# A change to a kernel

A Trainium2 kernel in raw Bass. Each change is traced through the code before it is run; then its result is given, and at the end why.

## The inputs

From the reference program:

~~~python
D_MODEL = 1024
BATCH = 1
SEQ = 512
DEPTH = 2
GRID_W = 64
CTX_LEN = 256
HEAD_DIM = 64
D_MIX = D_MODEL
W_SC = D_MIX // 4
W_CF = D_MIX // 4
W_GA = D_MIX // 4
W_WA = D_MIX - W_SC - W_CF - W_GA
N_HEADS_GA = W_GA // HEAD_DIM
N_KV_GA = N_HEADS_GA // 2
N_HEADS_WA = W_WA // HEAD_DIM
N_KV_WA = N_HEADS_WA // 2
SC_WIDTH = 3
CF_WIDTH = 31
WINDOW = 128
BLOCK = 128
ROPE_THETA = 10000.0
N_GROUPS = 4
N_PER_GROUP = 8
N_EXPERTS = N_GROUPS * N_PER_GROUP
TOP_K = 2
D_EXPERT = D_MODEL // 2
MOE_BLOCK = 128
NORM_EPS = 1e-6
NEG = -1e30
PROJ_SIZES = (W_SC, W_SC, W_SC, 2 * W_CF,
              W_GA, N_KV_GA * HEAD_DIM, N_KV_GA * HEAD_DIM,
              W_WA, N_KV_WA * HEAD_DIM, N_KV_WA * HEAD_DIM)
D_IN = sum(PROJ_SIZES)
kernel_name = 'hybrid_head_group_flow_block'
_drawn_inputs = setup_inputs
def setup_inputs(seed: int = 0) -> dict:
    key = jax.random.key(seed)
    ks = iter(jax.random.split(key, 27))
    L, D = DEPTH, D_MODEL
    def nrm(shape, scale):
        return jax.random.normal(next(ks), shape, jnp.float32) * scale
    def gain(shape):
        return 1.0 + nrm(shape, 0.05)
    return {
        'x': nrm((BATCH, SEQ, D), 1.0),
        'c': nrm((BATCH, D), 1.0),
        'ctx': nrm((BATCH, CTX_LEN, D), 1.0),
        'c_ctx': nrm((D,), 1.0),
        'mod_w': nrm((L, D, 6 * D), 0.5 * D ** -0.5),
        'mod_b': nrm((L, 6 * D), 0.02),
        'norm1_g': gain((L, D)),
        'norm2_g': gain((L, D)),
        'w_in': nrm((L, D, D_IN), D ** -0.5),
        'conv_a_w': nrm((L, SC_WIDTH, W_SC), SC_WIDTH ** -0.5),
        'conv_b_w': nrm((L, CF_WIDTH, W_CF), CF_WIDTH ** -0.5),
        'conv_b_b': nrm((L, W_CF), 0.02),
        'ln_b_g': gain((L, W_CF)),
        'ln_b_b': nrm((L, W_CF), 0.02),
        'qn_c_g': gain((L, HEAD_DIM)),
        'kn_c_g': gain((L, HEAD_DIM)),
        'qn_d_g': gain((L, HEAD_DIM)),
        'kn_d_g': gain((L, HEAD_DIM)),
        'sink_d': nrm((L, N_HEADS_WA), 0.5),
        'w_out': nrm((L, D_MIX, D), D_MIX ** -0.5),
        'rg_w': nrm((L, D, N_GROUPS), D ** -0.5),
        'rg_b': nrm((L, N_GROUPS), 0.01),
        're_w': nrm((L, D, N_EXPERTS), D ** -0.5),
        're_b': nrm((L, N_EXPERTS), 0.01),
        'e_gate': nrm((L, N_EXPERTS, D, D_EXPERT), D ** -0.5),
        'e_up': nrm((L, N_EXPERTS, D, D_EXPERT), D ** -0.5),
        'e_down': nrm((L, N_EXPERTS, D_EXPERT, D), D_EXPERT ** -0.5),
    }
def setup_inputs(seed=0):
    import zlib
    import numpy as np
    out = dict(_drawn_inputs(seed))
    spreads = {}
    factors = {'ctx': 2.824,
     'conv_b_b': 7.803,
     'ln_b_g': 5.269,
     'ln_b_b': 8.0,
     'qn_c_g': 8.0,
     'kn_c_g': 8.0,
     'qn_d_g': 8.0,
     'kn_d_g': 8.0,
     'sink_d': 8.0,
     'rg_b': 52.759,
     're_b': 6.211}
    for name, (base, spread) in spreads.items():
        noise = np.random.default_rng([zlib.crc32(name.encode()), seed]).standard_normal(out[name].shape)
        drawn = base * np.exp(spread * noise) if base else spread * noise
        out[name] = __import__('jax').numpy.asarray(drawn.astype(out[name].dtype))
    for name, factor in factors.items():
        out[name] = (out[name] * factor).astype(out[name].dtype)
    return out
~~~

## The kernel

This version passes the check below. Parts that the changes do not touch are left out, as marked.

~~~python
from contextlib import ExitStack
import concourse.bass as bass
from concourse import mybir
F32 = mybir.dt.float32
I32 = mybir.dt.int32
U32 = mybir.dt.uint32
ACT = mybir.ActivationFunctionType
ALU = mybir.AluOpType
AX = mybir.AxisListType
P = 128
D = 1024
KD = D // P
S = 512
C = 256
DEPTH = 2
XT, CT = S // P, C // P
NT = XT + CT
TOK = S + C
HD = 64
SCALE = HD ** -0.5
W_SC, W_CF, TAPS_A, TAPS_B = 256, 256, 3, 31
NG, NPG = 4, 8
NE = NG * NPG
DE = 512
B = 64
MAXB = NE + 2 * TOK // B
# ... lines 27 to 33 left out
for _name, _width in (("ident", P), ("ones", P), ("before", P), ("mask_prev", P), ("mask_next", P),
                      ("cos", XT * HD), ("sin", XT * HD), ("slot", 2 * B), ("limit", 2 * TOK // B // 2),
                      ("token", NT), ("slot_row", 1), ("half", 1), ("select", 2), ("eps", 1)):
    CONST[_name] = (_at, _width)
    _at += _width
# ... lines 39 to 45 stand in the diff
N_SMALL = _at
N_ROW = 4 * HD + 4 + NG + NE
SLOTS = 6
SLOT = 4096
QKV_UNITS = 2 * NT
QKV_AHEAD = 2
CONV_ORDER = (6, 7, 8, 9, 0, 1, 2, 3, 4, 5)
def steps_before_attention(layer):
# ... lines 54 to 57 left out
    mod = [("mod", n) for n in range(12 * DEPTH)]
    steps, mod = mod[:MOD_FIRST], mod[MOD_FIRST:]
    for n, step in enumerate(conv + qkv):
        beside = 2 if n == 9 else 0 if n in (14, 15, 21) else 1
        steps += [step, *mod[:beside]]
# ... lines 63 to 68 stand in the diff
    if kind == "mod":
        return "mod", n // 12, n % 12 * 512, 512
    if kind == "conv":
        first = 768 if n >= 6 else 512 if n >= 4 else 0
# ... lines 73 to 77 left out
        if chunk_of(layer, step) not in chunks:
            chunks.append(chunk_of(layer, step))
    return chunks + [("w_out", layer, c * 512, 512) for c in range(2)]
CHUNKS = [chunks_before_experts(layer) for layer in range(DEPTH)]
KINDS = ("gate", "up", "down")
HELD = 3
# ... lines 84 to 94 left out
    return sum(EXPERTS_AT[third] for kind, third in PIECES if piece_slot(layer, kind, third) == slot)
def chunk_turn(layer, j):
    slot = chunk_slot(layer, j)
    before = sum(chunks_in(m, slot) + pieces_in(m, slot) for m in range(layer))
# ... lines 99 to 102 left out
def hybrid_flow_block(nc, x, ctx_tokens, conditions, consts, smalls, rows, w_mod, w_in, w_out, w_router,
                      e_gate, e_up, e_down, out):
    stack = ExitStack()
    with stack:
        def sb(name, shape, dt=F32):
            return stack.enter_context(nc.sbuf_tensor(name, shape, dt))
        def sem(name):
            return stack.enter_context(nc.semaphore(name))
        def sems(name):
# ... lines 112 to 117 stand in the diff
        r2 = sb("r2", [P, 6144])
        r3 = sb("r3", [P, 6144])
        const = sb("const", [P, N_CONST])
        small = sb("small", [P, DEPTH, N_SMALL])
# ... lines 122 to 128 stand in the diff
        ln_rstd = sb("ln_rstd", [P, NT])
        qk_sum = sb("qk_sum", [P, 8])
        qk_std = sb("qk_std", [P, 8])
        qk_rstd = sb("qk_rstd", [P, 8])
# ... lines 133 to 135 left out
        nsink = sb("nsink", [P, DEPTH, 4])
        router_w = sb("router_w", [P, KD, NG + NE])
        h1T = r1[:, :].rearrange("p (i k t) -> p i k t", i=NT, k=KD)
        prob = r1[:, 0:1536].rearrange("p (b n) -> p b n", b=2)
# ... lines 140 to 146 stand in the diff
        square = r2[:, 3072:3072 + 1536].rearrange("p (i t) -> p i t", i=2)
        qk = r2[:, 4704:5088]
        qk_tmp = r2[:, 5088:5472]
        late_slots = [r2[:, 0:SLOT], r1[:, 0:SLOT], r3[:, 0:SLOT]]
# ... lines 151 to 156 left out
        xn = r3[:, :].rearrange("p (i n) -> p i n", i=NT)
        v_tok = r3[:, 0:1536].rearrange("p (i n) -> p i n", i=NT)
        qT = r3[:, 1536:4608].rearrange("p (i t) -> p i t", i=4)
        kT = r3[:, 4608:6144].rearrange("p (i t) -> p i t", i=2)
# ... lines 161 to 167 stand in the diff
        g2_block = r1[:, 5120:5632]
        y_pair = [v.rearrange("p (c n) -> p c n", c=2) for v in (
            r1[:, 0:2048], r1[:, 2048:4096], r2[:, 0:2048], r2[:, 2048:4096], r2[:, 4096:6144], r3[:, 4096:6144])]
        def part(first, *dims):
# ... lines 172 to 183 left out
        def sml(layer, name):
            a, n = SMALL[name]
            return small[:, layer, a:a + n]
        ident, ones = cst("ident"), cst("ones")
# ... lines 188 to 194 left out
        ps = stack.enter_context(nc.psum_tensor("ps", [P, 8, 512], F32))
        ps_flat = ps[:, :, :].rearrange("p b n -> p (b n)")
# ... lines 197 to 203 left out
        mod_rows, mod_turned, mod_ready = sem("mod_rows"), sem("mod_turned"), sem("mod_ready")
        xn_ready = sem("xn_ready")
        rms_std = sems("rms_std")
        h1_psum, h1_act, h1_vec = sem("h1_psum"), sem("h1_act"), sem("h1_vec")
        conv_psum, conv_act, conv_mul = sems("conv_psum"), sem("conv_act"), sem("conv_mul")
        pads_ready = sem("pads_ready")
        qkv_psum, qk_square, qk_sums, qk_stds = sem("qkv_psum"), sem("qk_square"), sem("qk_sums"), sem("qk_stds")
        qk_scaled, qk_ready, qkT_psum, qkT_ready = sem("qk_scaled"), sem("qk_ready"), sem("qkT_psum"), sem("qkT_ready")
        conv_done, ln_psum, ln_centred, ln_sq = sems("conv_done"), sem("ln_psum"), sem("ln_centred"), sem("ln_sq")
        ln_stds, ln_rstds, ln_done = sems("ln_stds"), sems("ln_rstds"), sems("ln_done")
# ... lines 214 to 220 stand in the diff
        router_in = sem("router_in")
        route_exp = sems("route_exp")
        chosen, rank_psum, onehots, list_psum, route_done = (sems("chosen"), sems("rank_psum"), sems("onehots"),
                                                             sems("list_psum"), sems("route_done"))
        idx_copied, gathered, scattered = sems("idx_copied"), sems("gathered"), sems("scattered")
        gate_psum, up_psum, silu_ready, hid_ready = sems("gate_psum"), sems("up_psum"), sems("silu_ready"), sems("hid_ready")
        xgT_psum, xgT_ready, hidT_psum, hidT_ready = sems("xgT_psum"), sems("xgT_ready"), sems("hidT_psum"), sems("hidT_ready")
        hidT_second = sems("hidT_second")
        y_psum, y_ready = sems("y_psum"), sems("y_ready")
        y_loaded = [sem(f"y_loaded_tile{i}_") for i in range(NT)]
# ... lines 231 to 235 left out
        def tiles_of(layer):
            return NT if layer == 0 else XT
        def streams_of(layer):
            return [(0, 0, S), (1, S, C)][:2 if layer == 0 else 1]
# ... lines 240 to 247 left out
        def units_of(layer):
            return [(i, g, kv, r) for i in range(tiles_of(layer)) for g in range(2) for kv in range(2) for r in range(2)]
# ... lines 250 to 253 left out
        TAPS_EARLY = 24
# ... lines 255 to 267 stand in the diff
        def mod_bank(n):
            return 5 + n % 2 if n < MOD_CONV else 0
        def turned_bank(n):
            return 7 if n < MOD_CONV else 1
# ... lines 272 to 279 left out
        def _(sp):
# ... lines 281 to 300 left out
            def load_piece(layer, kind, third, e):
                src = experts_of[kind][layer, bass.ds(e, 1), :, :].rearrange("o p n -> p (o n)")
                slot = piece_slot(layer, kind, third)
                sp.dma_start(slot_ap(slot), src).then_inc(slot_in[slot], 16)
            def reload(layer, third, e):
                end = blocks_up_to(e - HELD)
                sp.wait_ge(gate_psum[layer], end)
                load_piece(layer, "gate", third, e)
                sp.wait_ge(up_psum[layer], end)
# ... lines 310 to 315 stand in the diff
                n_chunks = len(CHUNKS[layer])
                for j in range(n_chunks):
                    if j >= SLOTS:
                        sp.wait_ge(*used(layer, j - SLOTS))
                    elif layer:
                        kind, third = PIECES[j]
                        if kind == "gate":
                            end = blocks_up_to(NE // HELD * HELD + third)
                        sp.wait_ge({"gate": gate_psum, "up": up_psum, "down": y_psum}[kind][layer - 1], end)
# ... lines 325 to 329 left out
                for n, (kind, third) in enumerate(PIECES):
                    if n < SLOTS:
                        sp.wait_ge(*used(layer, n_chunks + n - SLOTS))
                    elif n == SLOTS:
                        sp.wait_ge(out_psum[layer], 2 * tiles)
                    elif n == SLOTS + 1:
                        sp.wait_ge(logit_psum[layer], tiles)
                        sp.wait_ge(h2_stored[layer], 16 * tiles)
                    else:
# ... lines 339 to 344 stand in the diff
                for third in range(NE % HELD):
                    reload(layer, third, NE // HELD * HELD + third)
        @block.tensor
        def _(pe):
            def wait_chunk(layer, j):
                pe.wait_ge(slot_in[chunk_slot(layer, j)], 16 * chunk_turn(layer, j))
            def mod_sums(n):
                wait_chunk(0, chunk_index(0, ("mod", n)))
                if n >= 2:
                    pe.wait_ge(mod_rows, n - 1 if n <= MOD_CONV else n)
                w = chunk_ap(0, chunk_index(0, ("mod", n)))
                for k in range(2):
                    for g in range(4):
                        mm = pe.matmul(ps[32 * g:32 * g + 32, mod_bank(n), :], cond[:, 2 * g + k, :], w[:, 2 * g + k, :],
                                       start=(k == 0), stop=(k == 1), tile_position=(0, 32 * g))
                mm.then_inc(mod_psum[n // 12], 1)
# ... lines 361 to 367 stand in the diff
            def h1_transposes(layer, first, end):
                for i in range(first, end):
# ... lines 370 to 373 left out
                    for k in range(KD):
                        at = i % 2 * 1024 + k * P
                        mm = pe.transpose(ps_flat[:, at:at + P], xn[:, i, k * P:(k + 1) * P], ident)
                    mm.then_inc(h1_psum, 1)
# ... lines 378 to 382 left out
            def conv_projection(layer, ct):
# ... lines 384 to 395 left out
                for j, t0, tn in streams_of(layer):
                    for k in range(KD):
                        if layer == 0 and at == 0 and j == 0:
                            h1_slice_ready(k)
                        mm = pe.matmul(ps[:, (ct % 2) * 2 + j, 0:tn], w[:, k, col:col + P],
                                       h1T[:, t0 // P:(t0 + tn) // P, k, :], start=(k == 0), stop=(k == KD - 1))
                mm.then_inc(conv_psum[layer], 1)
            def qk_transposes(layer, u):
                i = u % NT
                pe.wait_ge(qk_ready, QKV_UNITS * layer + u + 1)
                if u >= 2:
# ... lines 407 to 413 stand in the diff
            def qkv_projection(layer, u):
# ... lines 415 to 421 left out
                if u >= 2:
                    pe.wait_ge(qk_scaled, QKV_UNITS * layer + u - 1)
# ... lines 424 to 488 left out
            def weigh(layer, pair, unit):
# ... lines 490 to 496 left out
                for n, t in enumerate(tiles):
                    at = 512 - w + n * P
                    for r in range(2):
                        mm = pe.matmul(ps[r * HD:(r + 1) * HD, 6 + pair % 2, 0:P],
# ... lines 501 to 504 left out
                pe.transpose(ps[:, 6 + pair % 2, P:2 * P], inverse[:, pair % 2, :], ident).then_inc(o_psum[layer], 1)
            def attention(layer):
                units = units_of(layer)
                pe.wait_ge(qkT_ready, QKV_UNITS * layer + NT)
# ... lines 509 to 516 stand in the diff
                for u, unit in enumerate(units):
                    attend(layer, u, unit, last_pT)
                    if u + 2 < len(units):
                        scores(layer, u + 2, units[u + 2])
                    if u % 2:
                        weigh(layer, u // 2, unit)
# ... lines 523 to 539 stand in the diff
                    pe.wait_ge(h2T_ready[layer], i)
                for k in range(KD):
                    mm = pe.transpose(ps_flat[:, 2048 + k * P:2048 + (k + 1) * P], h2_tok[:, i % 2, k * P:(k + 1) * P], ident)
                mm.then_inc(h2T_psum[layer], 1)
            def logits(layer, i):
# ... lines 545 to 547 left out
                for k in range(KD):
                    mm = pe.matmul(ps[:, 6 if i < early_tiles(layer) else 7, i * 36:(i + 1) * 36], h2T[:, i % 2, k, :], router_w[:, k, :],
                                   start=(k == 0), stop=(k == KD - 1))
# ... lines 551 to 560 stand in the diff
                    if i == 0:
                        wait_chunk(layer, n0 + c)
# ... lines 563 to 566 left out
                    w = chunk_ap(layer, n0 + c)
                    for k in range(8):
# ... lines 569 to 579 stand in the diff
                        logits(layer, i - 2)
                logits(layer, tiles - 2)
                h2_transposes(layer, tiles - 1)
                logits(layer, tiles - 1)
            def ranks(layer):
                tiles = tiles_of(layer)
# ... lines 586 to 657 left out
            for layer in range(DEPTH):
                turned = None
                started = False
                for kind, n in steps_before_attention(layer):
# ... lines 662 to 672 left out
                    if kind == "qkv":
                        if layer and n < QKV_AHEAD:
                            h1_transposes(layer, 2 * n, 2 * n + 2)
                        qkv_projection(layer, n)
                        if n in (LN_MEAN, LN_VAR):
# ... lines 678 to 684 stand in the diff
                        if 1 <= n < MOD_FIRST:
                            h1_transposes(0, 2 * n - 2, 2 * n)
                        if n == MOD_CONV:
                            pe.wait_ge(conv_act, 8 * layer + 8)
                            pe.wait_ge(conv_mul, 2 * layer + 2)
                        mod_sums(n)
                        turned = n
# ... lines 692 to 701 stand in the diff
        @block.vector
        def _(ve):
            steps = [0]
            def own(ins):
                steps[0] += 1
# ... lines 707 to 725 stand in the diff
                settle()
                nc.vector.tensor_scalar(xn[:, i, :], xres[:, i, :], rstd[:, i:i + 1], None,
                                        ALU.mult).then_inc(xn_ready, 1)
            def modulate(layer, i):
                ve.wait_ge(h1_psum, NT * layer + i + 1)
                j = 0 if i < XT else 1
                for k in range(KD // 2, KD):
                    at = i % 2 * 1024 + k * P
                    ins = nc.vector.tensor_scalar(h1T[:, i, k, :], ps_flat[:, at:at + P], amp[:, j, k:k + 1],
                                                  mod[:, layer, k, j:j + 1], ALU.mult, ALU.add)
                ins.then_inc(h1_vec, 1)
            def turn_half(i):
                ve.wait_ge(h1_psum, i + 1)
                at = i % 2 * 1024 + 512
                nc.vector.tensor_copy(h1T[:, i, KD // 2:KD, :].rearrange("p k t -> p (k t)"),
                                      ps_flat[:, at:at + 512]).then_inc(h1_vec, 1)
            def tokens_in(layer):
                if layer == 0:
# ... lines 744 to 746 left out
                            turn_half(i - 3)
                    for i in range(NT - 3, NT):
# ... lines 749 to 755 stand in the diff
                        for j, a, b in ((0, 0, XT), (1, XT, NT)):
                            ins = nc.vector.tensor_scalar(h1T[:, a:b, k, :], h1T[:, a:b, k, :], amp[:, j, k:k + 1],
# ... lines 758 to 765 stand in the diff
                    if n - 1 == 4:
# ... lines 767 to 920 left out
            def unit_sum(layer, u, unit):
# ... lines 922 to 929 left out
                nc.vector.reciprocal(inverse[:, u // 2 % 2, u % 2 * HD:(u % 2 + 1) * HD],
                                     total.to_broadcast([P, HD])).then_inc(inv_ready[layer], 1)
            def pair_out(layer, pair, unit):
                i, group, kv, _ = unit
                ve.wait_ge(o_psum[layer], pair + 1)
                own(nc.vector.tensor_copy(inv_rows[:, :], ps[:, 6 + pair % 2, P:2 * P]))
                settle()
                nc.vector.tensor_tensor(catT[:, 4 + 2 * group + kv, i * P:(i + 1) * P], ps[:, 6 + pair % 2, 0:P],
# ... lines 938 to 944 stand in the diff
                    if u % 2 == 0 and u:
                        pair_out(layer, u // 2 - 1, units[u - 1])
                pair_out(layer, len(units) // 2 - 1, units[-1])
            def residual(layer, u):
                tiles = tiles_of(layer)
                c, i = divmod(u, tiles)
# ... lines 951 to 957 stand in the diff
                nc.vector.tensor_tensor(scratch[:, u % 2, :], ps[:, u % 2, :], g1_b[:, j, cols], ALU.mult).then_inc(out_read[layer], 1)
                ve.wait_ge(out_read[layer], u + 1)
                nc.vector.tensor_tensor(xres[:, i, cols], xres[:, i, cols], scratch[:, u % 2, :], ALU.add).then_inc(x_mid[layer], 1)
            def norm2(layer, i):
# ... lines 962 to 968 stand in the diff
                    ve.wait_ge(h2T_psum[layer], i - 1)
                    ve.wait_ge(h2_stored[layer], 16 * (i - 1))
                own(nc.vector.scalar_tensor_tensor(out=h2_tok[:, i % 2, :], in0=xres[:, i, :], scalar=rstd[:, i:i + 1],
                                                   in1=amp2_b[:, j, :], op0=ALU.mult, op1=ALU.mult))
                settle()
                nc.vector.tensor_tensor(h2_tok[:, i % 2, :], h2_tok[:, i % 2, :], sh2_b[:, j, :],
                                        ALU.add).then_inc(h2_ready[layer], 1)
# ... lines 976 to 1129 left out
            def experts(layer):
# ... lines 1131 to 1145 left out
                def weighted(q):
                    if layer == 0:
                        nc.vector.tensor_copy(qk_sum[:, 0:1], list_context[:, bass.ds(q, 1)]).then_inc(g2_ready[layer], 1)
                        ve.wait_ge(g2_ready[layer], 2 * q + 1)
                        nc.vector.scalar_tensor_tensor(out=g2_block, in0=g2_rows[:, 1, :], scalar=qk_sum[:, 0:1],
                                                       in1=g2_rows[:, 0, :], op0=ALU.mult, op1=ALU.add).then_inc(g2_ready[layer], 1)
                        ve.wait_ge(g2_ready[layer], 2 * q + 2)
                def rows_out(q):
                    ve.wait_ge(y_psum[layer], q + 1)
                    nc.vector.tensor_tensor(y_rows, ps[:, 3, :], g2_block if layer == 0 else g2_rows[:, 0, :],
# ... lines 1156 to 1162 stand in the diff
                nc.vector.memset(qk_std[:, 1:2], 0.0).then_inc(y_ready[layer], 1)
                product(0)
# ... lines 1165 to 1180 left out
            for layer in range(DEPTH):
# ... lines 1182 to 1187 left out
                glu_product(layer)
                for tap in range(TAPS_EARLY):
# ... lines 1190 to 1202 stand in the diff
                    if TAPS_EARLY + u < TAPS_B:
# ... lines 1204 to 1206 left out
                    store_qk(layer, u)
                    if u == LN_MEAN:
# ... lines 1209 to 1215 stand in the diff
                    if u > tiles:
                        norm2(layer, u - tiles - 1)
                    residual(layer, u)
                norm2(layer, tiles - 1)
# ... lines 1220 to 1227 left out
        def _(ac):
            steps = [0]
            def own(ins):
                steps[0] += 1
                ins.then_inc(act_step, 1)
            def settle():
                ac.wait_ge(act_step, steps[0])
# ... lines 1235 to 1261 left out
            def modulate_slices():
# ... lines 1263 to 1265 left out
                for k in H1_BY_SCALAR:
                    for j, a, b in ((0, 0, XT), (1, XT, NT)):
                        ins = nc.scalar.activation(h1T[:, a:b, k, :], h1T[:, a:b, k, :], ACT.Identity,
                                                   bias=mod[:, 0, k, j:j + 1], scale=amp[:, j, k:k + 1])
                    ins.then_inc(h1_act, 1)
            def tokens_in(layer):
                for n in range(NT + 1):
                    if n < NT:
                        rms_of_tokens(layer, n)
                    if n >= 1:
# ... lines 1276 to 1283 stand in the diff
                    ac.wait_ge(conv_psum[layer], CONV_AT[ct] + 1)
# ... lines 1285 to 1287 left out
                    for j, t0, tn in streams_of(layer):
                        src = ps[:, i * 2 + j, 0:tn]
                        if ct < 2:
                            ins = nc.scalar.copy(catT[:, i, t0:t0 + tn], src)
# ... lines 1292 to 1347 left out
            def unit_pT(layer, u, unit):
# ... lines 1349 to 1354 left out
                nc.scalar.copy(probT[:, u % 2, 512 - w:TOK], ps_flat[:, 2048 + 512 - w:2048 + TOK]).then_inc(pT_ready[layer], 1)
            def attention(layer):
                units = units_of(layer)
                ac.wait_ge(qkv_psum, QKV_UNITS * layer + QKV_UNITS)
                unit_exp(layer, 0, units[0])
                unit_exp(layer, 1, units[1])
                for u in range(0, len(units), 2):
                    for v in (u, u + 1):
                        unit_pT(layer, v, units[v])
# ... lines 1364 to 1380 stand in the diff
                if i >= 2:
# ... lines 1382 to 1385 left out
                nc.scalar.activation(rstd[:, i:i + 1], ssq[:, i:i + 1], ACT.Sqrt, bias=eps, scale=1.0 / D).then_inc(rms_std[layer], 1)
# ... lines 1387 to 1417 left out
            for layer in range(DEPTH):
# ... lines 1419 to 1421 left out
                for kind, n in steps_before_attention(layer):
# ... lines 1423 to 1439 left out
                    if kind == "qkv":
# ... lines 1441 to 1444 left out
                            ln_roots(layer)
# ... lines 1446 to 1459 stand in the diff
                experts(layer)
        @block.gpsimd
        def _(po):
            count = po.alloc_register("count")
            count_in = po.alloc_register("count_in")
            po.dma_start(xres[:, 0:XT, :], x.rearrange("o (i p) n -> p (o i) n", p=P)).then_inc(latents_in, 16)
            po.dma_start(xres[:, XT:NT, :], ctx_tokens.rearrange("o (i p) n -> p (o i) n", p=P)).then_inc(context_in, 16)
            for layer in range(DEPTH):
                tiles = tiles_of(layer)
# ... lines 1469 to 1474 stand in the diff
                    po.wait_ge(h2_stored[layer], 16 * (i + 1))
                nc.gpsimd.memset(xg, 0.0).then_inc(xg_cleared, 1)
                po.wait_ge(xg_cleared, layer + 1)
                po.wait_ge(route_done[layer], 1)
# ... lines 1479 to 1542 left out
    ac = (token % GRID_W).astype(np.float32)[:, None] * inv
# ... lines 1544 to 1556 left out
def kernel(**inputs):
# ... lines 1558 to 1562 left out
    def by_partition(v):
        return v.reshape(-1, P).T
# ... lines 1565 to 1567 left out
    def columns_by_partition(v, *ends):
        layers = v.shape[0]
        parts = [v[:, :, a:b].reshape(layers, KD, P, b - a).transpose(0, 2, 1, 3).reshape(layers, -1)
                 for a, b in zip((0,) + ends, ends)]
        return _np.concatenate(parts, axis=1)
# ... lines 1573 to 1579 stand in the diff
        ], axis=1))
        rows.append(_np.concatenate([a["qn_c_g"][layer], a["kn_c_g"][layer], a["qn_d_g"][layer], a["kn_d_g"][layer],
# ... lines 1582 to 1603 left out
~~~

## The check

Each version is built for the chip and then run in the instruction-level simulator with its race detector on. The run must end, and the outputs must be finite and agree with the reference within bounds. A version can fail by a data race, a semaphore race, a deadlock, NaN or inf, wrong values, a read of memory that it has not written, or a refusal by the build. The simulator fills memory that was never written with NaN and refuses most reads of bytes that still belong to an earlier tile. The race detector takes semaphore waits and drains, with what follows from them, as order. Queue order serves between TensorE's matmuls and transposes, except in the row-tile case below; on another engine it does not order a compute instruction's write after an earlier compute instruction's read, whatever the distance. It also counts as data races, when nothing orders them, two engines on one PSUM bank and 32-partition quadrant, reads included; two matmuls from different row tiles of one tiling mode into one bank and quadrant; and two Pool instructions in which different Q7 cores both read or both write the same 16 partitions, the cores being counted from each operand's start partition. A wait on an engine's compute instruction covers its earlier compute instructions. Most reads of SBUF or PSUM bytes last written under another tensor's name are refused, padding included.

## Change 1, to the kernel above

~~~diff
--- before.py
+++ after.py
@@ -39,7 +39,7 @@
 N_CONST = _at
 SMALL = {}
 _at = 0
-for _name, _width in (("norm1", KD), ("norm2", KD), ("mod_b", 6 * KD), ("conv_a", 2 * TAPS_A),
+for _name, _width in (("norm1", KD), ("mod_b", 2 * KD), ("norm2", 32), ("mod_b_rows", 32), ("conv_a", 2 * TAPS_A),
                       ("conv_b", 2 * TAPS_B), ("conv_bias", 2), ("ln_g", 2), ("ln_b", 2)):
     SMALL[_name] = (_at, _width)
     _at += _width
@@ -63,6 +63,8 @@
         mod = mod[beside:]
     return steps
 MOD_FIRST = 4
+MOD_TURNED = [m * 12 + n for m in range(DEPTH) for n in range(4)]
+MOD_ROWS = [m * 12 + n for m in range(DEPTH) for n in range(4, 12)]
 MOD_CONV = MOD_FIRST + 11
 def chunk_of(layer, step):
     kind, n = step
@@ -112,6 +114,8 @@
             return [sem(f"{name}{layer}") for layer in range(DEPTH)]
         h2_dram = [nc.dram_tensor(f"h2_dram{l}", ((TOK, S)[l] * 2, D // 2), F32, kind="Internal").ap() for l in range(DEPTH)]
         y_dram = [nc.dram_tensor(f"y_dram{l}", ((2 * (TOK, S)[l] + B) * 2, D // 2), F32, kind="Internal").ap() for l in range(DEPTH)]
+        mod_part = [nc.dram_tensor(f"mod_part{l}", (4, 2, 4 * D), F32, kind="Internal").ap() for l in range(DEPTH)]
+        mod_vec = [nc.dram_tensor(f"mod_vec{l}", (2, 4 * D), F32, kind="Internal").ap() for l in range(DEPTH)]
         ring = sb("ring", [P, SLOTS, SLOT])
         xres = sb("xres", [P, NT, D])
         r1 = sb("r1", [P, 6144])
@@ -122,7 +126,8 @@
         row = sb("row", [P, DEPTH, N_ROW])
         cond = sb("cond", [P, KD, 32])
         mod_row = sb("mod_row", [P, 512])
-        mod = sb("mod", [P, DEPTH, 6 * KD, 2])
+        mod = sb("mod", [P, DEPTH, 2 * KD, 2])
+        mod_in = sb("mod_in", [P, 256])
         amp = sb("amp", [P, 2, KD])
         ssq = sb("ssq", [P, NT])
         rstd = sb("rstd", [P, NT])
@@ -140,7 +145,7 @@
         probT = r1[:, 1536:3072].rearrange("p (b n) -> p b n", b=2)
         h2T = r1[:, 0:2048].rearrange("p (b k t) -> p b k t", b=2, k=KD)
         h2_tok = r1[:, 2048:4096].rearrange("p (b n) -> p b n", b=2)
-        scratch = r1[:, 4096:5120].rearrange("p (b n) -> p b n", b=2)
+        g1_b = r1[:, 4096:6144].rearrange("p (j n) -> p j n", j=2)
         catT = r2[:, :].rearrange("p (k t) -> p k t", k=8)
         glu_w = 15 + S + 15 + C + 15
         glu = r2[:, 3072:3072 + 2 * glu_w].rearrange("p (i t) -> p i t", i=2)
@@ -161,7 +166,7 @@
         cx_w = 1 + S + 1 + C + 1
         cx = r3[:, 1536:1536 + 2 * cx_w].rearrange("p (i t) -> p i t", i=2)
         conv_a = r3[:, 4608:6144].rearrange("p (i t) -> p i t", i=2)
-        g1_b = r3[:, 0:2048].rearrange("p (j n) -> p j n", j=2)
+        scratch = r3[:, 0:1024].rearrange("p (b n) -> p b n", b=2)
         amp2_b = r3[:, 2048:4096].rearrange("p (j n) -> p j n", j=2)
         sh2_b = r3[:, 4096:6144].rearrange("p (j n) -> p j n", j=2)
         g2_rows = r1[:, 4096:5120].rearrange("p (j n) -> p j n", j=2)
@@ -214,7 +219,10 @@
         s_psum, neg_max, exp_done, sink_exp = sems("s_psum"), sems("neg_max"), sems("exp_done"), sems("sink_exp")
         pT_psum, pT_ready, o_psum, o_ready = sems("pT_psum"), sems("pT_ready"), sems("o_psum"), sems("o_ready")
         inv_ready = sems("inv_ready")
-        amp_ready, bc_psum, bc_ready = sems("amp_ready"), sems("bc_psum"), sems("bc_ready")
+        amp_ready = sems("amp_ready")
+        bc_ready = {"g1": sems("g1_ready"), "norm2": sems("norm2_ready"), "g2": sems("g2_rows_ready")}
+        mod_stored, mod_loaded, mod_summed, mod_vec_ready = (sem("mod_stored"), sem("mod_loaded"), sem("mod_summed"),
+                                                             sem("mod_vec_ready"))
         out_psum, out_read, x_mid = sems("out_psum"), sems("out_read"), sems("x_mid")
         h2_ready, h2_stored = sems("h2_ready"), sems("h2_stored")
         h2T_psum, h2T_ready, logit_psum = sems("h2T_psum"), sems("h2T_ready"), sems("logit_psum")
@@ -255,13 +263,15 @@
         CONV_ACT = {ct: n + 1 for n, ct in enumerate(CONV_ORDER[:8])}
         CONV_MUL = {4: 1, 5: 2}
         CONV_AT = {ct: n for n, ct in enumerate(CONV_ORDER)}
-        VECTORS = [("g1", 16, g1_b), ("sh2", 24, sh2_b), ("amp2", None, amp2_b), ("g2", 40, g2_rows)]
+        VECTORS = [("g1", g1_b), ("sh2", sh2_b), ("amp2", amp2_b), ("g2", g2_rows)]
         def bc_list(layer):
-            return [(n, m, dst, j) for n, m, dst in VECTORS for j, _, _ in streams_of(layer)]
+            return [(n, dst, j) for n, (_, dst) in enumerate(VECTORS) for j, _, _ in streams_of(layer)]
         def bc_before(layer, name):
             return [v[0] for v in VECTORS].index(name) * len(streams_of(layer))
-        def bc_bank(b):
-            return 2 + 2 * (b % 2)
+        def turned_before(n):
+            return sum(m < n for m in MOD_TURNED)
+        def stored_before(n):
+            return 32 * sum(m < n for m in MOD_ROWS)
         block = stack.enter_context(nc.Block())
         def chunk_index(layer, step):
             return CHUNKS[layer].index(chunk_of(layer, step))
@@ -310,6 +320,16 @@
                 load_piece(layer, "up", third, e)
                 sp.wait_ge(y_psum[layer], end)
                 load_piece(layer, "down", third, e)
+            def broadcasts(layer, first, end, signal):
+                done = bc_ready[signal][layer]
+                for b in range(first, end):
+                    n, dst, j = bc_list(layer)[b]
+                    src = mod_vec[layer][j:j + 1, n * D:(n + 1) * D]
+                    if dst is g2_rows:
+                        sp.dma_start(dst[0:HD, j, :], src[:, 0:512].partition_broadcast(HD)).then_inc(done, 16)
+                        sp.dma_start(dst[HD:P, j, :], src[:, 512:D].partition_broadcast(HD)).then_inc(done, 16)
+                    else:
+                        sp.dma_start(dst[:, j, :], src.partition_broadcast(P)).then_inc(done, 16)
             def blocks_up_to(e):
                 return sp.value_load(blk_table[0:1, bass.ds(e + 1, 1)], min_val=1, max_val=MAXB)
             for layer in range(DEPTH):
@@ -339,6 +359,15 @@
                         sp.wait_ge(route_done[layer], 1)
                         sp.wait_ge(gathered[layer], 16)
                     load_piece(layer, kind, third, third)
+                    if n == 3:
+                        sp.wait_ge(qkv_psum, QKV_UNITS * (layer + 1))
+                        sp.wait_ge(mod_vec_ready, 16 * (layer + 1))
+                        broadcasts(layer, 0, bc_before(layer, "sh2"), "g1")
+                        sp.wait_ge(o_psum[layer], len(units_of(layer)) // 2)
+                        broadcasts(layer, bc_before(layer, "sh2"), bc_before(layer, "g2"), "norm2")
+                    if n == SLOTS:
+                        sp.wait_ge(x_mid[layer], 2 * tiles)
+                        broadcasts(layer, bc_before(layer, "g2"), len(bc_list(layer)), "g2")
                 with sp.Fori(1, NE // HELD) as turn:
                     for third in range(HELD):
                         reload(layer, third, HELD * turn + third)
@@ -361,7 +390,7 @@
             def mod_turn(n):
                 pe.wait_ge(mod_rows, n + 1)
                 for t in range(4):
-                    at = 8 * n + 2 * t
+                    at = 8 * turned_before(n) + 2 * t
                     mm = pe.matmul(ps[:, turned_bank(n), at:at + 2], mod_row[:, t * P:(t + 1) * P], cst("select"),
                                    start=True, stop=True)
                 mm.then_inc(mod_turned, 1)
@@ -407,7 +436,7 @@
                     pe.wait_ge(qkT_ready, QKV_UNITS * layer + u - 1)
                 elif layer == 0:
                     pe.wait_ge(mod_rows, MOD_CONV)
-                    pe.wait_ge(mod_ready, 3)
+                    pe.wait_ge(mod_ready, 2)
                 for r in range(2 if is_full(layer, i) else 0):
                     pe.transpose(ps[:, 6 + u % 2, r * P:(r + 1) * P], qk[:, r * P:(r + 1) * P], ident)
                 pe.transpose(ps[:, 6 + u % 2, 2 * P:3 * P], qk[:, 256:384], ident).then_inc(qkT_psum, 1)
@@ -509,8 +538,8 @@
                 pe.wait_ge(ln_centred, 3 * layer + 3)
                 scores(layer, 0, units[0])
                 if layer == 0:
-                    mod_turn(12 * DEPTH - 1)
-                    pe.wait_ge(mod_ready, 4)
+                    pe.wait_ge(mod_ready, 3)
+                    pe.wait_ge(mod_rows, 12 * DEPTH)
                 scores(layer, 1, units[1])
                 qk_transposes(layer, QKV_UNITS - 1)
                 last_pT = None
@@ -523,17 +552,6 @@
                     last_pT = (pT_ready[layer], u + 1)
                 pe.wait_ge(o_ready[layer], len(units) // 2)
                 return last_pT
-            def broadcast(layer, b):
-                _, column, _, j = bc_list(layer)[b]
-                if column is None:
-                    pe.wait_ge(amp_ready[layer], 4)
-                if b >= 2:
-                    pe.wait_ge(bc_ready[layer], b - 1)
-                for k in range(KD):
-                    value = amp[:, j, k:k + 1] if column is None else mod[:, layer, column + k, j:j + 1]
-                    mm = pe.transpose(ps_flat[:, bc_bank(b) * 512 + k * P:bc_bank(b) * 512 + (k + 1) * P],
-                                      value.to_broadcast([P, P]), ident)
-                mm.then_inc(bc_psum[layer], 1)
             def h2_transposes(layer, i):
                 pe.wait_ge(h2_ready[layer], i + 1)
                 if i >= 1:
@@ -551,10 +569,6 @@
                 mm.then_inc(logit_psum[layer], 1)
             def out_projection(layer):
                 tiles = tiles_of(layer)
-                nb = bc_before(layer, "g2")
-                sent = len(streams_of(layer))
-                for b in range(sent):
-                    broadcast(layer, b)
                 n0 = [c[0] for c in CHUNKS[layer]].index("w_out")
                 for u in range(2 * tiles):
                     c, i = divmod(u, tiles)
@@ -569,11 +583,6 @@
                         mm = pe.matmul(ps[:, u % 2, :], catT[:, k, i * P:(i + 1) * P], w[:, k, :],
                                        start=(k == 0), stop=(k == 7))
                     mm.then_inc(out_psum[layer], 1)
-                    if sent < nb:
-                        broadcast(layer, sent)
-                        sent += 1
-                        if sent == nb:
-                            pe.wait_ge(bc_ready[layer], nb)
                     if c == 1 and i >= 1:
                         h2_transposes(layer, i - 1)
                     if c == 1 and i >= 2:
@@ -678,7 +687,7 @@
                             ln_sums(layer, 0 if n == LN_MEAN else 1)
                         if n == LN_VAR + 1:
                             ln_spread(layer)
-                    if turned is not None and turned < 12 * DEPTH - 1:
+                    if turned in MOD_TURNED:
                         mod_turn(turned)
                         turned = None
                     if kind == "mod":
@@ -692,10 +701,7 @@
                 last_pT = attention(layer)
                 pe.wait_ge(*last_pT)
                 out_projection(layer)
-                for b in range(bc_before(layer, "g2"), len(bc_list(layer))):
-                    broadcast(layer, b)
                 ranks(layer)
-                pe.wait_ge(bc_ready[layer], len(bc_list(layer)))
                 lists(layer)
                 pe.wait_ge(route_done[layer], 1)
                 experts(layer)
@@ -707,19 +713,31 @@
                 ins.then_inc(vec, 1)
             def settle(back=0):
                 ve.wait_ge(vec, steps[0] - back)
-            def amplitude(layer, name, column, before):
+            def amplitude(layer):
                 for j in range(2):
-                    ins = nc.vector.scalar_tensor_tensor(out=amp[:, j, :], in0=mod[:, layer, column:column + KD, j],
-                                                         scalar=1.0, in1=sml(layer, name), op0=ALU.add, op1=ALU.mult)
+                    ins = nc.vector.scalar_tensor_tensor(out=amp[:, j, :], in0=mod[:, layer, KD:2 * KD, j],
+                                                         scalar=1.0, in1=sml(layer, "norm1"), op0=ALU.add, op1=ALU.mult)
                     ins.then_inc(amp_ready[layer], 1)
-                ve.wait_ge(amp_ready[layer], before + 2)
+                ve.wait_ge(amp_ready[layer], 2)
             def mod_copy(layer, first, end, n, turned):
                 ve.wait_ge(mod_turned, turned)
                 bias = sml(layer, "mod_b")[:, 4 * first:4 * end].unsqueeze(2).to_broadcast([P, 4 * (end - first), 2])
-                at = 8 * (12 * layer + first)
+                at = 8 * (4 * layer + first)
                 nc.vector.tensor_tensor(mod[:, layer, 4 * first:4 * end, :],
                                         ps[:, n, at:at + 8 * (end - first)].rearrange("p (t j) -> p t j", j=2), bias,
                                         ALU.add).then_inc(mod_ready, 1)
+            def mod_sum(layer):
+                ve.wait_ge(mod_loaded, 16 * (layer + 1))
+                for n in (128, 64):
+                    own(nc.vector.tensor_tensor(mod_in[:, 0:n], mod_in[:, 0:n], mod_in[:, n:2 * n], ALU.add))
+                    settle()
+                both = mod_in[:, 0:64].rearrange("p (j e) -> p j e", j=2)
+                own(nc.vector.tensor_tensor(both, both, sml(layer, "mod_b_rows").unsqueeze(1).to_broadcast([P, 2, 32]), ALU.add))
+                settle()
+                scales = both[64:96, :, :]
+                nc.vector.scalar_tensor_tensor(out=scales, in0=scales, scalar=1.0,
+                                               in1=sml(layer, "norm2")[64:96, :].unsqueeze(1).to_broadcast([32, 2, 32]),
+                                               op0=ALU.add, op1=ALU.mult).then_inc(mod_summed, 1)
             def scale_tokens(layer, i):
                 ve.wait_ge(rms_std[layer], i + 1)
                 own(nc.vector.reciprocal(rstd[:, i:i + 1], rstd[:, i:i + 1]))
@@ -749,7 +767,7 @@
                         turn_half(i)
                     mod_copy(0, 0, MOD_FIRST, turned_bank(0), MOD_FIRST)
                     ve.wait_ge(mod_ready, 1)
-                    amplitude(layer, "norm1", KD, 0)
+                    amplitude(layer)
                     ve.wait_ge(h1_act, NT)
                     ve.wait_ge(h1_vec, NT)
                     for k in H1_BY_VECTOR:
@@ -758,8 +776,8 @@
                                                           mod[:, layer, k, j:j + 1], ALU.mult, ALU.add)
                         ins.then_inc(h1_vec, 1)
                     return
-                ve.wait_ge(mod_ready, 4)
-                amplitude(layer, "norm1", KD, 0)
+                ve.wait_ge(mod_ready, 3)
+                amplitude(layer)
                 for n in range(NT + 2):
                     if n < NT:
                         combine(layer - 1, n)
@@ -938,7 +956,11 @@
                                         inv_rows[:, :], ALU.mult).then_inc(o_ready[layer], 1)
             def attention(layer):
                 units = units_of(layer)
+                if layer == 0:
+                    ve.wait_ge(mod_stored, 32 * len(MOD_ROWS))
                 for u, unit in enumerate(units):
+                    if layer == 0 and u in (8, 24):
+                        mod_sum(u // 16)
                     unit_sum(layer, u, unit)
                     if u + 2 < len(units):
                         unit_max(layer, u + 2, units[u + 2])
@@ -951,7 +973,7 @@
                 j = 0 if i < XT else 1
                 ve.wait_ge(out_psum[layer], u + 1)
                 if u == 0:
-                    ve.wait_ge(bc_ready[layer], bc_before(layer, "sh2"))
+                    ve.wait_ge(bc_ready["g1"][layer], 16 * len(streams_of(layer)))
                 cols = slice(c * 512, (c + 1) * 512)
                 if u >= 2:
                     ve.wait_ge(x_mid[layer], u - 1)
@@ -962,7 +984,7 @@
                 j = 0 if i < XT else 1
                 ve.wait_ge(rms_std[layer], NT + i + 1)
                 if i == 0:
-                    ve.wait_ge(bc_ready[layer], bc_before(layer, "g2"))
+                    ve.wait_ge(bc_ready["norm2"][layer], 32 * len(streams_of(layer)))
                 own(nc.vector.reciprocal(rstd[:, i:i + 1], rstd[:, i:i + 1]))
                 settle()
                 if i >= 2:
@@ -1156,7 +1178,7 @@
                                             ALU.mult).then_inc(y_ready[layer], 1)
                 ve.wait_ge(xgT_psum[layer], 1)
                 turn_in()
-                ve.wait_ge(bc_ready[layer], len(bc_list(layer)))
+                ve.wait_ge(bc_ready["g2"][layer], 32 * len(streams_of(layer)))
                 if layer == 0:
                     own(nc.vector.tensor_tensor(g2_rows[:, 1, :], g2_rows[:, 1, :], g2_rows[:, 0, :], ALU.subtract))
                 settle()
@@ -1190,13 +1212,12 @@
                     conv_b_tap(layer, tap)
                 conv_a_group(layer)
                 if layer == 0:
-                    mod_copy(0, MOD_FIRST, 12, turned_bank(MOD_FIRST), MOD_CONV)
-                    mod_copy(1, 0, MOD_CONV - 12, turned_bank(MOD_FIRST), MOD_CONV)
+                    mod_copy(1, 0, MOD_CONV - 12, turned_bank(MOD_FIRST), turned_before(MOD_CONV))
                 for u in range(QKV_UNITS):
                     if u == QKV_UNITS - 1:
                         unit_max(layer, 0, units_of(layer)[0])
                         if layer == 0:
-                            mod_copy(1, MOD_CONV - 12, 12, turned_bank(MOD_CONV), 24)
+                            mod_copy(1, MOD_CONV - 12, 4, turned_bank(MOD_CONV), len(MOD_TURNED))
                         unit_max(layer, 1, units_of(layer)[1])
                     if layer == 0 or u >= QKV_AHEAD:
                         rotate(layer, u)
@@ -1209,7 +1230,6 @@
                         ln_centre(layer)
                     if u == LN_VAR:
                         ln_root(layer)
-                amplitude(layer, "norm2", 4 * KD, 2)
                 attention(layer)
                 tiles = tiles_of(layer)
                 for u in range(2 * tiles):
@@ -1276,8 +1296,10 @@
                         modulate(layer, n - 1)
             def mod_sums(n):
                 ac.wait_ge(mod_psum[n // 12], n % 12 + 1)
-                if n >= 1:
-                    ac.wait_ge(mod_turned, n)
+                if n - 1 in MOD_TURNED:
+                    ac.wait_ge(mod_turned, turned_before(n))
+                if n - 1 in MOD_ROWS:
+                    ac.wait_ge(mod_stored, stored_before(n))
                 nc.scalar.copy(mod_row[:, :], ps[:, mod_bank(n), :]).then_inc(mod_rows, 1)
             def conv_copies(layer, tiles):
                 for ct in tiles:
@@ -1364,17 +1386,6 @@
                     if u + 2 < len(units):
                         for v in (u + 2, u + 3):
                             unit_exp(layer, v, units[v])
-            def store_broadcasts(layer, first, end):
-                for b in range(first, end):
-                    _, _, dst, j = bc_list(layer)[b]
-                    ac.wait_ge(bc_psum[layer], b + 1)
-                    at = bc_bank(b) * 512
-                    if dst is g2_rows:
-                        ac.wait_ge(logit_psum[layer], tiles_of(layer))
-                        nc.scalar.copy(dst[0:HD, j, :], ps_flat[0:HD, at:at + 512])
-                        nc.scalar.copy(dst[HD:P, j, :], ps_flat[HD:P, at + 512:at + 1024]).then_inc(bc_ready[layer], 1)
-                    else:
-                        nc.scalar.copy(dst[:, j, :], ps_flat[:, at:at + 1024]).then_inc(bc_ready[layer], 1)
             def norm2(layer, i):
                 tiles = tiles_of(layer)
                 ac.wait_ge(x_mid[layer], tiles + i + 1)
@@ -1446,14 +1457,12 @@
                         if n == LN_VAR + 1:
                             ln_silu(layer)
                 attention(layer)
-                store_broadcasts(layer, 0, bc_before(layer, "g2"))
                 tiles = tiles_of(layer)
                 for i in range(tiles):
                     norm2(layer, i)
                     if i >= 1:
                         store_h2T(layer, i - 1)
                 store_h2T(layer, tiles - 1)
-                store_broadcasts(layer, bc_before(layer, "g2"), len(bc_list(layer)))
                 ac.wait_ge(chosen[layer], 2)
                 nc.scalar.activation(part(1092, NT, NG + 1)[:, 0:tiles, :], part(1062, NT, NG + 1)[:, 0:tiles, :],
                                      ACT.Exp).then_inc(route_exp[layer], 1)
@@ -1469,6 +1478,21 @@
                 if layer:
                     po.wait_ge(logit_psum[layer - 1], tiles_of(layer - 1))
                 po.dma_start(router_w[:, :, :], w_router[layer].rearrange("(k p) n -> p k n", p=P)).then_inc(router_in, 16)
+                if layer == 0:
+                    for n in MOD_ROWS:
+                        po.wait_ge(mod_rows, n + 1)
+                        at = (n % 12 - 4) * 512
+                        for j in range(2):
+                            po.dma_start(mod_part[n // 12][:, j, at:at + 512], mod_row[j:P:32, :]).then_inc(mod_stored, 16)
+                    po.wait_ge(mod_stored, 32 * len(MOD_ROWS))
+                    for m in range(DEPTH):
+                        if m:
+                            po.wait_ge(mod_vec_ready, 16 * m)
+                        po.dma_start(mod_in[:, :].rearrange("p (q e) -> p q e", q=8),
+                                     mod_part[m].rearrange("g j (p e) -> p (g j) e", p=P)).then_inc(mod_loaded, 16)
+                        po.wait_ge(mod_summed, m + 1)
+                        po.dma_start(mod_vec[m].rearrange("j (p e) -> p j e", p=P),
+                                     mod_in[:, 0:64].rearrange("p (j e) -> p j e", j=2)).then_inc(mod_vec_ready, 16)
                 for i in range(tiles):
                     po.wait_ge(h2_ready[layer], i + 1)
                     po.dma_start(h2_dram[layer].rearrange("(t h) n -> t (h n)", h=2)[i * P:(i + 1) * P, :], h2_tok[:, i % 2, :]).then_inc(h2_stored[layer], 16)
@@ -1573,7 +1597,8 @@
     smalls, rows = [], []
     for layer in range(DEPTH):
         smalls.append(_np.concatenate([
-            by_partition(a["norm1_g"][layer]), by_partition(a["norm2_g"][layer]), by_partition(a["mod_b"][layer]),
+            by_partition(a["norm1_g"][layer]), by_partition(a["mod_b"][layer][:2 * D]),
+            _np.pad(a["norm2_g"][layer].reshape(32, 32), ((64, 32), (0, 0))), a["mod_b"][layer][2 * D:].reshape(P, 32),
             a["conv_a_w"][layer].reshape(TAPS_A, 2, P).transpose(2, 1, 0).reshape(P, -1),
             a["conv_b_w"][layer].reshape(TAPS_B, 2, P).transpose(2, 1, 0).reshape(P, -1),
             by_partition(a["conv_b_b"][layer]), by_partition(a["ln_b_g"][layer]), by_partition(a["ln_b_b"][layer]),
~~~

### Trace

1. Hunks in order.
 - SMALL: `mod_b` 48→16 columns, `norm2` 8→32, new `mod_b_rows` 32.
 - MOD_TURNED (n%12<4) and MOD_ROWS (the rest).
 - DRAM `mod_part`, `mod_vec`; `mod` shrinks, SBUF `mod_in` [P,256].
 - `g1_b` to r1[4096:6144], `scratch` to r3[0:1024].
 - Semaphores: `bc_psum` gone, `bc_ready` split in three, `mod_stored/loaded/summed/vec_ready` added.
 - VECTORS, `bc_list`, `turned_before`, `stored_before`.
 - SP: `broadcasts` by DMA at n==3 and n==SLOTS.
 - PE: `mod_turn` column, `mod_ready` thresholds, `broadcast` and its waits removed.
 - VE: `amplitude`, `mod_copy`, new `mod_sum`, new thresholds.
 - ACT: `mod_sums` waits, `store_broadcasts` removed.
 - Pool: stores, loads and stores again. Host: packing.

2. Packing. Tuple order is norm1, mod_b, norm2, mod_b_rows, conv_a; the host order matches: 8, `[:2*D]` giving 16, the pad 64+32+32 rows by 32, then 4096 values reshaped (128,32). Widths agree.

3. Is mod_row overwritten while it is still read? MOD_TURNED = 0-3, 12-15; MOD_ROWS = 4-11, 16-23. ACT n=1 waits `mod_turned` 1; n=4 waits 4; n=5 waits `mod_stored` 32; n=12 waits 256; n=13 waits `mod_turned` 5; n=16 waits 8; n=17 waits 288; n=23 waits 480. Pool waits `mod_rows, n + 1` and issues two DMAs of 16 each. The DMAs for n=5 need `mod_rows` 6, which needs 32 first, so no later increment can fill an earlier wait. No cycle: Pool's loop only needs mod_rows.

4. Turned columns. n=12 writes at 8*4=32; `mod_copy(1, 0, 3...)` reads 8*(4+0)=32 and waits turned_before(15)=7. n=15 writes bank 1 at 56; the copy reads 8*(4+3)=56 and waits 8. `mod_ready` reaches 1, 2, 3. `qk_transposes` waits 2, which covers both bank 7 readers.

5. PE waits lost with mod_turn(4..11): could bank 5 or 6 be rewritten before ACT read it? `pe.wait_ge(mod_rows, n - 1 if n <= MOD_CONV else n)`: n=6 waits 5, so the copy of n=4 has ended. For n=16 it waits 16, covering bank 0. mod_turn(12) to (14) still run, so the passage into qkv is as before. In attention, `mod_rows, 12 * DEPTH` and `mod_ready, 3` stand before scores(1), where the old mod_turn(23) and `mod_ready, 4` stood. VE does unit_max(0), needing only scores 0, then the third copy, so there is no cycle. `turned` left at 4..11 is skipped by `if turned in MOD_TURNED`.

6. mod_part addressing. `mod_row[j:P:32, :]` is partitions j, 32+j, 64+j, 96+j, the four partial sums written at `ps[32 * g:32 * g + 32`. The partition step is in the leading dim of a DMA; the DMA page's warning is about non-leading dims. Columns (n%12-4)*512 run 0..3584, filling 4096. The load is [128, 8, 32], with q = 2g+j and index 32p+e. Pool waits 512 before it reads, so all DRAM bytes have landed; the Trainium skill (DMA: Bandwidth & Descriptors) says that only the full increment means this.

7. mod_sum arithmetic. n=128: q0..3 += q4..7 (g0+g2, g1+g3). n=64: q0,1 += q2,3. Result is [j,e]. Bias is 32p+e of mod_b[2D:]. Original columns 2D.. are g1, sh2, scale2, g2; scale2 is 2048..3071, partitions 64..95, exactly `both[64:96, :, :]` and the norm2 pad. Out equals in0, and both SBUF inputs start at partition 64, the same quadrant, so the VectorE cross-quadrant hazard is absent. Each dependent op follows `settle()`. VECTORS n=0..3 index that order.

8. mod_in reuse. Pool waits `mod_summed` 1, stores; m=1 waits `mod_vec_ready` 16 before loading. VE's second sum waits `mod_loaded` 32. Layer 0 has 48 units, so u=8 and u=24 both occur, with u//16 = 0 and 1. Ordered.

9. VE waits `mod_stored` 512 before attention. The wait replaces the order once given by mod_turned 24 for any reuse of mod_row; the definitions of `inverse` and `inv_rows` are left out. It is satisfied before Pool loads.

10. g1_b over h1T's tail: are there readers left? SP waits `qkv_psum` 12*(layer+1); h1T is read last by qkv projections, and its VE/ACT writers come before those matmuls. prob, probT, h2T, h2_tok all lie below 4096. The late slot on r1 covers 0:4096. Views in left-out lines cannot be checked.

11. sh2_b and amp2_b over qT/kT (r3 1536:6144). SP waits `o_psum` = len(units)/2, the last transpose on PE, and every score and weigh was issued before it. scratch r3[0:1024] over v_tok is written after `out_psum`, later on PE. Closed.

12. g2_rows (r1 4096:5120) over g1_b. SP waits `x_mid` 2*tiles; the last x_mid add follows the last g1_b multiply, itself waited by `out_read`. Closed. VE norm2 also waits rms_std, which ACT gives after x_mid, so later writes over scratch follow its read.

13. Counts. Layer 0: g1 two DMAs = 32 = 16*2; norm2 four = 64 = 32*2; g2 two halves by two streams = 64. Layer 1: 16, 32, 32. g2 halves: partitions 0..63 get 0:512, 64..127 get 512:1024, as the old copies did.

14. Can SP's waits close a cycle? At n==3 all chunks, w_out included, are issued in the earlier loop. qkv_psum, mod_vec_ready (Pool, VE u=8) and o_psum need nothing later from SP. Residual needs g1, norm2 needs the second group, both issued before n=4. At n==SLOTS, x_mid needs only those. `mod_vec_ready` 32 in layer 1 was met in layer 0. No cycle.

15. Removed bc waits on PE. They guarded banks 2-5 against ACT's broadcast copies, now gone. h2_transposes write banks 4-5 after `pe.wait_ge(*last_pT)`. ACT norm2 still waits x_mid, hence out_psum. Banks close.

16. Space. Growth is 192 (small) - 512 (mod) + 1024 = 704 bytes. Printed tensors: ring 98304, xres 24576, r1-r3 73728, together 196608; const about 5212, small 1296, row 2368, cond 1024, mod_row 2048, mod 256, mod_in 1024, router 1152, the rest about 264: about 211252 of about 212800 usable. Some 1.5 KB remain for the left-out declarations, so the total cannot be formed; a refusal is possible but not shown.

17. Legality. `src.partition_broadcast(P)` takes a [1,1024] DRAM slice; its result shape is not stated anywhere, and a size-1 dim is the only doubt. Broadcast sources may repeat. DMA operands are SBUF and DRAM only.

18. Weighing. No certain fault was found. The riskiest new access is the g1_b DMA into h1T's tail during attention, closed by `sp.wait_ge(qkv_psum, QKV_UNITS * (layer + 1))`. Residual risks are SBUF space and the broadcast shape. The forecast is a pass.

Verdict before the run: it passes the check (chance of passing: 77 in 100).

### Result

The version passed the check. It also gave the right result on a Trainium2 chip.

## Why change 1 passed

A near version failed with a semaphore race:

~~~text
SemaphoreRace: DVE (I-5287) waits for semaphore $170 bc_ready0 >= 32, which can be met by SP (I-123) (incremented it to 16), SP (I-124) (incremented it to 32) and also by SP (I-128) (incremented it to 80), SP (I-129) (incremented it to 96): on hardware the wait may pass after either.
~~~

From that version to this one:

~~~diff
--- before.py
+++ after.py
@@ -220,5 +220,6 @@
         pT_psum, pT_ready, o_psum, o_ready = sems("pT_psum"), sems("pT_ready"), sems("o_psum"), sems("o_ready")
         inv_ready = sems("inv_ready")
-        amp_ready, bc_ready = sems("amp_ready"), sems("bc_ready")
+        amp_ready = sems("amp_ready")
+        bc_ready = {"g1": sems("g1_ready"), "norm2": sems("norm2_ready"), "g2": sems("g2_rows_ready")}
         mod_stored, mod_loaded, mod_summed, mod_vec_ready = (sem("mod_stored"), sem("mod_loaded"), sem("mod_summed"),
                                                              sem("mod_vec_ready"))
@@ -320,13 +321,14 @@
                 sp.wait_ge(y_psum[layer], end)
                 load_piece(layer, "down", third, e)
-            def broadcasts(layer, first, end):
+            def broadcasts(layer, first, end, signal):
+                done = bc_ready[signal][layer]
                 for b in range(first, end):
                     n, dst, j = bc_list(layer)[b]
                     src = mod_vec[layer][j:j + 1, n * D:(n + 1) * D]
                     if dst is g2_rows:
-                        sp.dma_start(dst[0:HD, j, :], src[:, 0:512].partition_broadcast(HD)).then_inc(bc_ready[layer], 16)
-                        sp.dma_start(dst[HD:P, j, :], src[:, 512:D].partition_broadcast(HD)).then_inc(bc_ready[layer], 16)
+                        sp.dma_start(dst[0:HD, j, :], src[:, 0:512].partition_broadcast(HD)).then_inc(done, 16)
+                        sp.dma_start(dst[HD:P, j, :], src[:, 512:D].partition_broadcast(HD)).then_inc(done, 16)
                     else:
-                        sp.dma_start(dst[:, j, :], src.partition_broadcast(P)).then_inc(bc_ready[layer], 16)
+                        sp.dma_start(dst[:, j, :], src.partition_broadcast(P)).then_inc(done, 16)
             def blocks_up_to(e):
                 return sp.value_load(blk_table[0:1, bass.ds(e + 1, 1)], min_val=1, max_val=MAXB)
@@ -361,10 +363,10 @@
                         sp.wait_ge(qkv_psum, QKV_UNITS * (layer + 1))
                         sp.wait_ge(mod_vec_ready, 16 * (layer + 1))
-                        broadcasts(layer, 0, bc_before(layer, "sh2"))
+                        broadcasts(layer, 0, bc_before(layer, "sh2"), "g1")
                         sp.wait_ge(o_psum[layer], len(units_of(layer)) // 2)
-                        broadcasts(layer, bc_before(layer, "sh2"), bc_before(layer, "g2"))
+                        broadcasts(layer, bc_before(layer, "sh2"), bc_before(layer, "g2"), "norm2")
                     if n == SLOTS:
                         sp.wait_ge(x_mid[layer], 2 * tiles)
-                        broadcasts(layer, bc_before(layer, "g2"), len(bc_list(layer)))
+                        broadcasts(layer, bc_before(layer, "g2"), len(bc_list(layer)), "g2")
                 with sp.Fori(1, NE // HELD) as turn:
                     for third in range(HELD):
@@ -972,5 +974,5 @@
                 ve.wait_ge(out_psum[layer], u + 1)
                 if u == 0:
-                    ve.wait_ge(bc_ready[layer], 16 * bc_before(layer, "sh2"))
+                    ve.wait_ge(bc_ready["g1"][layer], 16 * len(streams_of(layer)))
                 cols = slice(c * 512, (c + 1) * 512)
                 if u >= 2:
@@ -983,5 +985,5 @@
                 ve.wait_ge(rms_std[layer], NT + i + 1)
                 if i == 0:
-                    ve.wait_ge(bc_ready[layer], 16 * bc_before(layer, "g2"))
+                    ve.wait_ge(bc_ready["norm2"][layer], 32 * len(streams_of(layer)))
                 own(nc.vector.reciprocal(rstd[:, i:i + 1], rstd[:, i:i + 1]))
                 settle()
@@ -1177,5 +1179,5 @@
                 ve.wait_ge(xgT_psum[layer], 1)
                 turn_in()
-                ve.wait_ge(bc_ready[layer], 16 * (len(bc_list(layer)) + len(streams_of(layer))))
+                ve.wait_ge(bc_ready["g2"][layer], 32 * len(streams_of(layer)))
                 if layer == 0:
                     own(nc.vector.tensor_tensor(g2_rows[:, 1, :], g2_rows[:, 1, :], g2_rows[:, 0, :], ALU.subtract))
~~~

The place that could most easily have broken is the completion count of the new broadcast DMAs. SP issues the `g1` group and later the `norm2` group, and VE waits for the first group alone before its first use of `g1_b`. In this version each group has its own semaphore through `done = bc_ready[signal][layer]`, so `ve.wait_ge(bc_ready["g1"][layer], 16 * len(streams_of(layer)))` needs 32 in layer 0, and only the two g1 DMAs can supply it.

The near version put all groups on `bc_ready[layer]`, and the same wait was `16 * bc_before(layer, "sh2")`, also 32. The message names I-123 and I-124 (raising it to 16 and 32) and also I-128 and I-129 (to 80 and 96). 96 is two g1 plus four norm2 DMAs, so those are likely the last two of the norm2 group. SP waits for `o_psum` between the groups, but never for the g1 DMAs' completion.

The deciding rule is in the message and in the Trainium skill (DMA: Bandwidth & Descriptors): a DMA runs on up to 16 engines that finish independently, so a later DMA's increments can fill an earlier wait on a shared semaphore when they are ordered neither after that wait nor after the increments it counts. Within each group all waits ask for the full total: 32, 64 and 64 in layer 0; 16, 32 and 32 in layer 1.

The trace in hindsight. The forecast was right. Step 13 decides it: it recounts the three totals correctly, each equal to everything its own semaphore receives, though it does not say why the groups must be apart. Step 3 applies that rule properly to `mod_stored`, step 8 to the loads and stores.

Step 3 is right in its details: "The DMAs for n=5 need `mod_rows` 6, which needs 32 first" holds, and "n=23 waits 480" does too: seven rows of 16..22 plus eight of layer 0 make 15 times 32.

Steps 9, 10 and 16 leaned on lines left out, and step 17 left the shape of `partition_broadcast` open. The pass settles that the build accepts the space and the broadcast, and the chip run gave the right result.

To carry over. When several groups of DMAs replace engine copies and are awaited at different points, check that each wait asks for the full total of its semaphore, or that earlier DMAs are awaited before later ones are issued on it.
